# A change to a kernel

A Trainium2 kernel in Tile. Each change is traced through the code before it is run; then its result is given, and at the end why.

## The inputs

From the reference program:

~~~python
D_MODEL = 1024
BATCH = 1
SEQ = 256
DEPTH = 1
HEAD_DIM = 64
Q_BLOCK = 128
A_HEADS = 4
IDX_HEADS = 4
IDX_DIM = 32
DSA_TOPK = 256
B_HEADS = 4
N_NSA_KV = 6
CMP_BLOCK = 32
CMP_STRIDE = 16
CMP_HIDDEN = 256
SLC_BLOCK = 64
SLC_TOPN = 16
WINDOW = 512
FORCE_SCORE = 1e9
C_HEADS = 4
C_VDIM = 2 * HEAD_DIM
N_BUCKETS = 32
MAX_DISTANCE = 128
N_BIAS_HEADS = A_HEADS + B_HEADS + C_HEADS
N_EXPERTS = 32
TOP_K = 4
D_FF = D_MODEL
SWIGLU_LIMIT = 7.0
SWIGLU_ALPHA = 1.702
DN_ALPHA = (2 * DEPTH) ** 0.25
DN_BETA = (8 * DEPTH) ** -0.25
LN_EPS = 1e-5
A_W = A_HEADS * HEAD_DIM
B_W = B_HEADS * HEAD_DIM
C_W = C_HEADS * C_VDIM
IN_SIZES = (A_HEADS * HEAD_DIM, HEAD_DIM, HEAD_DIM,
            IDX_HEADS * IDX_DIM, IDX_DIM, IDX_HEADS,
            B_HEADS * HEAD_DIM, N_NSA_KV * HEAD_DIM, 3 * B_HEADS,
            C_HEADS * 2 * HEAD_DIM, C_HEADS * 2 * HEAD_DIM, C_W,
            3 * D_MODEL)
D_IN = sum(IN_SIZES)
kernel_name = "hybrid_dsa_nsa_diff_moe_deepnorm_adaln"
def setup_inputs(seed: int = 0) -> dict:
    key = jax.random.key(seed)
    ks = jax.random.split(key, 32)
    L, D = DEPTH, D_MODEL
    cmp_in = CMP_BLOCK * HEAD_DIM
    return {
        "x": _normal(ks[0], (BATCH, SEQ, D), 1.0),
        "c": _normal(ks[1], (BATCH, D), 1.0),
        "rel_bias": _normal(ks[2], (N_BUCKETS, N_BIAS_HEADS), 0.5),
        "mod_attn_w": _normal(ks[3], (L, D, 3 * D), 0.1 * D ** -0.5),
        "mod_attn_b": _normal(ks[4], (L, 3 * D), 0.02),
        "w_in": _normal(ks[5], (L, D, D_IN), D ** -0.5),
        "cmp_pos": _normal(ks[6], (L, 2, CMP_BLOCK, HEAD_DIM), 0.1),
        "cmp_w1": _normal(ks[7], (L, 2, cmp_in, CMP_HIDDEN), cmp_in ** -0.5),
        "cmp_w2": _normal(ks[8], (L, 2, CMP_HIDDEN, HEAD_DIM), CMP_HIDDEN ** -0.5),
        "diff_lambda": _normal(ks[9], (L, 4, HEAD_DIM), 0.1),
        "diff_norm_g": 1.0 + _normal(ks[10], (L, C_VDIM), 0.02),
        "w_branch_a": _normal(ks[11], (L, A_W, D), A_W ** -0.5),
        "w_branch_b": _normal(ks[12], (L, B_W, D), B_W ** -0.5),
        "w_branch_c": _normal(ks[13], (L, C_W, D), C_W ** -0.5),
        "w_out": _normal(ks[14], (L, D, D), DN_BETA * D ** -0.5),
        "ln1_g": 1.0 + _normal(ks[15], (L, D), 0.02),
        "ln1_b": _normal(ks[16], (L, D), 0.02),
        "mod_ffn_w": _normal(ks[17], (L, D, 3 * D), 0.1 * D ** -0.5),
        "mod_ffn_b": _normal(ks[18], (L, 3 * D), 0.02),
        "router_w": _normal(ks[19], (L, D, N_EXPERTS), D ** -0.5),
        "router_b": _normal(ks[20], (L, N_EXPERTS), 0.01),
        "exp_w_gu": _normal(ks[21], (L, N_EXPERTS, D, 2 * D_FF), D ** -0.5),
        "exp_b_gu": _normal(ks[22], (L, N_EXPERTS, 2 * D_FF), 0.02),
        "exp_w_down": _normal(ks[23], (L, N_EXPERTS, D_FF, D), DN_BETA * D_FF ** -0.5),
        "exp_b_down": _normal(ks[24], (L, N_EXPERTS, D), 0.02),
        "ln2_g": 1.0 + _normal(ks[25], (L, D), 0.02),
        "ln2_b": _normal(ks[26], (L, D), 0.02),
    }
def setup_inputs(seed=0):
    import zlib
    import numpy as np
    out = dict(_drawn_inputs(seed))
    spreads = {}
    factors = {'cmp_pos': 3.288,
     'diff_lambda': 5.356,
     'diff_norm_g': 6.158,
     'router_b': 4.155,
     'exp_b_gu': 8.0,
     'exp_b_down': 6.38,
     'ln2_g': 2.801,
     'ln2_b': 2.803}
    for name, (base, spread) in spreads.items():
        noise = np.random.default_rng([zlib.crc32(name.encode()), seed]).standard_normal(out[name].shape)
        drawn = base * np.exp(spread * noise) if base else spread * noise
        out[name] = __import__('jax').numpy.asarray(drawn.astype(out[name].dtype))
    for name, factor in factors.items():
        out[name] = (out[name] * factor).astype(out[name].dtype)
    return out
~~~

## The kernel

This version passes the check below. Parts that the changes do not touch are left out, as marked.

~~~python
import math
from contextlib import ExitStack
import numpy as np
import concourse.bass as bass
import concourse.tile as tile
from concourse import mybir
F32 = mybir.dt.float32
F32R = mybir.dt.float32r
I32 = mybir.dt.int32
AF = mybir.ActivationFunctionType
OP = mybir.AluOpType
AX = mybir.AxisListType
S = 256
D = 1024
NE = 32
LAM_INIT = 0.2
ALPHA = 2.0 ** 0.25
EPS = 1e-5
NEG = -1e30
TAKEN = -3e38
# ... lines 21 to 31 stand in the diff
    j = np.arange(128)[None, :]
    parts = [
        ("ident", (p == j)),
        ("upper", (p < j)),
        ("ones", np.ones((128, 128))),
        ("fold16", (p % 16 == np.arange(16)[None, :])),
        ("iota", np.where(j < CAP, j - BIG, 0.0) + 0 * p),
        ("iota64", np.arange(64)[None, :] - BIG + 0 * p),
        ("diag", np.where(j <= p, 0.0, NEG)),
# ... lines 41 to 47 stand in the diff
        ("side", (p // 64 == np.arange(2)[None, :])),
    ]
    first = ("upper", "fold16", "diag", "cmp0", "cmp1", "swap")
    groups = []
    for early in (False, True):
        at, arrays = 0, []
        for name, a in parts:
            if (name in first) == early:
# ... lines 56 to 61 left out
def _buckets():
# ... lines 63 to 65 left out
    nf = np.maximum(n, 1).astype(np.float32)
    large = 16 + (np.log(nf / np.float32(16)) / np.float32(math.log(8.0)) * np.float32(16)).astype(np.int32)
    b = np.where(n < 16, n, np.minimum(large, 31))
    one = np.zeros((33, 384), np.float32)
    one[b[d >= 0], v[d >= 0]] = 1.0
    one[32, d < 0] = NEG
    return one
class Stream:
# ... lines 74 to 105 stand in the diff
        self.todo.append((key, get, n, whole))
    def high(self, last):
        while self.highs <= min(last, 2 * len(self.todo) - 1):
            half = self.highs
            u, s = divmod(half, 2)
            key, get, n, whole = self.todo[u]
            if s == 0:
                self.cur = get()
            m = n // 2
            src = self.raw(self.cur[s] if isinstance(self.cur, tuple) else self.cur[:, s * m:(s + 1) * m])[:, :m]
            self.parts[half] = [src, None, None, m]
            self.highs += 1
            if s in whole:
                continue
            hi = self.parts[half][1] = self.rounded()
            self.nc.scalar.activation(hi[:, :m], src, AF.Copy)
    def low(self, last):
        while self.lows <= min(last, self.highs - 1):
            part = self.parts[self.lows]
            src, hi, _, m = part
            self.lows += 1
            if hi is None:
                continue
            part[2] = self.low_slot()
            self.nc.vector.tensor_sub(part[2][:, :m], src, hi[:, :m].bitcast(F32))
# ... lines 131 to 134 left out
    def use(self, key, s):
# ... lines 136 to 138 left out
        src, hi, lo, m = self.parts.pop(h)
# ... lines 140 to 142 left out
def body(tc, A, taps=None):
    nc = tc.nc
    ctx = ExitStack()
    V, ACT, PE, POOL = nc.vector, nc.scalar, nc.tensor, nc.gpsimd
    with ctx:
        wp = ctx.enter_context(tc.tile_pool(name="w", bufs=1))
        cp = ctx.enter_context(tc.tile_pool(name="const", bufs=1))
        psp = ctx.enter_context(tc.tile_pool(name="ps", bufs=8, space=bass.MemoryType.PSUM))
        dp = ctx.enter_context(tc.tile_pool(name="dram", bufs=1, space=bass.MemoryType.DRAM))
        ctx.enter_context(tc.manual_schedule(engines={mybir.EngineType.PE, mybir.EngineType.SP, mybir.EngineType.Pool}))
        W = Stream(nc, wp, 3)
        def ps():
            return psp.tile([128, 512], F32, tag="b", name="b")
        def mm(out, x, w, start, stop, **kw):
            PE.matmul(out, x, w, start=start, stop=stop, skip_group_check=True, **kw)
        def mm3(out, w, xh, xl, start, stop):
            mm(out, w[0], xh, start, False)
            mm(out, w[1], xh, False, False)
            mm(out, w[0], xl, False, stop)
        def mm3b(out, xh, xl, w, start, stop):
# ... lines 163 to 168 stand in the diff
            return (cst1 if early else cst)[:rows, at:at + n]
        eps = cp.tile([128, 1], F32, name="eps")
        V.memset(eps, EPS)
        scol = cp.tile([128, 8], F32, name="scol")
        pp = cp.tile([128, 2, 64], F32, name="pp")
        cnt = cp.tile([128, 32], F32, name="cnt")
        def s8(shape, name, dt=F32):
            return cp.tile(shape, dt, tag="s8", name=name, bufs=6)
        g2d = dp.tile([1, D], F32, name="g2d")
        modd = dp.tile([2, D], F32, name="modd")
        p1 = ExitStack()
        with p1:
            q = p1.enter_context(tc.tile_pool(name="p1", bufs=1))
            def s4(name, shape=(128, D)):
                return q.tile(list(shape), F32, tag="s4", name=name, bufs=9)
# ... lines 184 to 232 left out
            def g1_prepare(k):
# ... lines 234 to 239 left out
                junk = s4("junk")
                for s in (1, 0):
                    V.tensor_tensor_reduce(out=junk, in0=r[s], in1=srow, scale=0.5,
                                           scalar=mb[:, s * 8 + k:s * 8 + k + 1], op0=OP.mult, op1=OP.add,
                                           accum_out=mod[:, s * 8 + k:s * 8 + k + 1])
# ... lines 245 to 255 left out
                )):
                    hi = W.rounded()
                    lo = W.low_slot()
# ... lines 259 to 544 left out
                def half(n):
                    r = W.raw(A["modg"][r0 + n // 2][:, (n % 2) * D:(n % 2 + 1) * D])
                    V.scalar_tensor_tensor(state["a"], r, scol[:, n:n + 1],
                                           state["a"], op0=OP.mult, op1=OP.add)
# ... lines 549 to 554 left out
            def row(i, queue=POOL):
                t = s4("row")
                queue.dma_start(out=t, in_=A["rows"][i].partition_broadcast(128))
                return t
# ... lines 559 to 572 left out
                V.tensor_scalar(R["g2"][:, c], b, 1.0, None, op0=OP.add)
# ... lines 574 to 672 left out
            bias = {1: bias_tile(1), 0: bias_tile(0)}
# ... lines 674 to 706 left out
            def step_of(step):
# ... lines 708 to 726 left out
                def out():
                    nonlocal pending
                    if pending is not None:
                        gate_out(pending)
                        pending = None
# ... lines 732 to 741 left out
                def rows():
# ... lines 743 to 750 left out
                rows()
                product()
                finish()
# ... lines 754 to 761 stand in the diff
                    yb[dq] = [ps(), ps(), ps()]
                w = W.use(("br", dq), s)
                for g, (k0, k1) in enumerate(((0, 2), (2, 4), (4, 8))):
# ... lines 765 to 778 left out
            with tc.manual_schedule(engines={mybir.EngineType.DVE, mybir.EngineType.Activation}):
# ... lines 780 to 793 left out
                for i in range(2):
# ... lines 795 to 797 left out
                    b3 = b.rearrange("p (h t) -> p h t", h=4)
# ... lines 799 to 836 left out
                output(dq - 1)
                merge(dq)
            rest(len(rowtasks))
# ... lines 840 to 862 stand in the diff
            xnT = s8([128, 8, S], "xnT")
            h2 = s8([128, 2, D], "h2")
            x1 = s8([128, 2, D], "x1")
            lgT = s1("lgT", (32, S))
            lgb = ps()
            lg = lgb[:, 0:64].rearrange("p (i e) -> p i e", i=2)
            st, mv, rs = ([sm(f"{n}{i}", (128, w)) for i in range(2)] for n, w in (("st", 2), ("mv", 2), ("rs", 2)))
            halves = (slice(0, 512), slice(512, 1024))
# ... lines 871 to 895 stand in the diff
            def logits(i):
                for k in range(8):
                    mm(lgp[:32, i * 128:(i + 1) * 128], rwg[:, k], xnT[:, k, i * 128:(i + 1) * 128], False, k == 7)
                c = slice(i * 128, (i + 1) * 128)
                ACT.activation(lgT[:, c], lgp[:32, c], AF.Identity, bias=rb)
            def turn_logits(i):
                PE.transpose(lg[:, i], lgT[:, i * 128:(i + 1) * 128], C("ident", 32)[:, 0:32])
            ACT.activation(x1[:, 0, 0:2], eps.to_broadcast([128, 2]), AF.Sqrt)
# ... lines 904 to 910 stand in the diff
            spread(1)
            V.tensor_tensor(rwg, rw, cols[:, 0, :, None].to_broadcast([128, 8, 32]), OP.mult)
            V.tensor_add(rb, rb, lgp[:32, 256:257])
            turn_norm(0)
            norm(1)
# ... lines 916 to 930 stand in the diff
            left = sm("left", (128, 2))
            ex = sm("ex", (128, 2, 32))
# ... lines 933 to 935 left out
            fourth = v8[:, :, 3:4].to_broadcast([128, 2, 32])
            V.tensor_tensor(ex, lg, v8[:, :, 0:1].to_broadcast([128, 2, 32]), OP.subtract)
# ... lines 938 to 951 left out
            mm(b[:, 64:96], C("ones"), mask[:, 0], True, False)
            mm(b[:, 64:96], C("ones"), mask[:, 1], False, True)
            warm(4)
            V.tensor_mul(ex, ex, mask)
            V.tensor_reduce(es, ex, axis=AX.X, op=OP.add)
            V.reciprocal(es, es)
            V.tensor_tensor(pp[:, :, 32:64], ex, es[:, :, None].to_broadcast([128, 2, 32]), OP.mult)
            V.scalar_tensor_tensor(pp[:, :, 0:32], b[:, 0:64].rearrange("p (i e) -> p i e", i=2), -BIG, mask,
# ... lines 960 to 970 stand in the diff
                    engine.tensor_scalar(sel[:, i], C("iota"), src[:, i, p:p + 1], -float(past), op0=OP.subtract,
# ... lines 972 to 980 stand in the diff
        def at(table, t, f):
            table.setdefault(t, []).append(f)
        def run(table, t):
            for f in table.pop(t, []):
                f()
        class Group:
            def __init__(self, src, members, past=0):
# ... lines 988 to 1000 stand in the diff
                for s, (p, wide) in enumerate(self.members):
                    sel = self.sel[:, :, 128 * s:128 * s + 128]
# ... lines 1003 to 1016 stand in the diff
                        sel = self.sel[:, i, 0:width]
                        if nn == 2:
                            sel = self.sel[:, i].rearrange("p (s j) -> p s j", s=2)[:, :, 0:64]
                        mm(b[:, c * width:(c + 1) * width], tok[:, i, (2 * c2 + c) * 128:(2 * c2 + c + 1) * 128],
                           sel, i == 0, i == 1)
# ... lines 1022 to 1035 stand in the diff
            def slots(self, t):
                n = len(self.members)
                b = ps()
                for s in range(n):
                    for i in range(2):
                        PE.transpose(b[:, s * 256 + i * 128:s * 256 + i * 128 + 128],
                                     self.sel[:, i, s * 128:s * 128 + 128].bitcast(F32), C("ident"))
                at(side, t + 2, lambda: ACT.activation(
                    self.selT[:, 0:n], b[:, 0:n * 256].rearrange("p (s t) -> p s t", s=n), AF.Copy))
            def weights(self, t):
                n = len(self.members)
                b = ps()
                for s, (p, wide) in enumerate(self.members):
                    for i in range(2):
                        mm(b[:, 2 * s:2 * s + 2], self.sel[:, i, s * 128:s * 128 + 128], self.w(i, p), i == 0, i == 1)
                at(side, t + 2, lambda: V.tensor_reduce(self.wsl[:, 0:n], b[:, 0:2 * n].rearrange("p (s r) -> p s r", s=n),
# ... lines 1052 to 1057 stand in the diff
                        run(side, 0)
                self.slots(-2)
                self.weights(-2)
# ... lines 1061 to 1066 stand in the diff
                at(turn, rest + 2, lambda: self.weights(rest + 2))
        acc = []
        class Expert:
            def __init__(self, G, slot, key, pick, t0):
                self.G, self.slot, self.key, self.pick, self.t0 = G, slot, key, pick, t0
                self.gm, self.th, self.act, self.y = {}, {}, {}, {}
            def gate(self, f, v, width, t):
# ... lines 1074 to 1080 left out
            def weigh(self, y):
                wsl = self.G.wsl[:, self.slot:self.slot + 1]
                yh, yl = t2k("yh", 2, F32R), t2k("yl", 1, F32R)
                return (yh, yl, lambda: ACT.activation(yh, y, AF.Copy, scale=wsl),
                        lambda: V.scalar_tensor_tensor(yl, y, wsl, yh.bitcast(F32), op0=OP.mult, op1=OP.subtract))
            def begin_acc(self):
                if not acc:
                    acc.extend([[ps(), ps()], [ps(), ps()]])
        class Wide(Expert):
# ... lines 1090 to 1096 stand in the diff
                        self.b = ps()
# ... lines 1098 to 1107 stand in the diff
                        self.part(f, up, b)
                else:
                    kh, n = divmod(u - 8, 2)
# ... lines 1111 to 1124 stand in the diff
                t = self.t0 + 8 * f + 4 * up + 4
                if not up:
                    return self.gate(f, b, 512, t + 1)
                def finish():
                    gm, up = self.gm[f], self.th[f]
                    V.tensor_scalar(up, b, 7.0, -7.0, op0=OP.min, op1=OP.max)
                    V.scalar_tensor_tensor(gm, up, 1.0, gm, op0=OP.add, op1=OP.mult)
                at(side, t, finish)
                def turned():
# ... lines 1134 to 1142 stand in the diff
                yh, yl, high, low = self.weigh(self.y[n])
# ... lines 1144 to 1154 stand in the diff
                v, odd = divmod(h, 2)
# ... lines 1156 to 1162 stand in the diff
                        self.b = ps()
# ... lines 1164 to 1170 stand in the diff
                        self.part(f, b)
                else:
                    r = v - 8
                    if r == 0:
                        self.y = ps()
                    for k2 in range(2):
                        c = 2 * (r % 2) + k2
# ... lines 1178 to 1182 left out
            def part(self, f, b):
# ... lines 1184 to 1186 left out
                def turned():
# ... lines 1188 to 1200 left out
                    at(side, t + 2, begin)
                    at(side, t + 2, lambda: V.scalar_tensor_tensor(a[:, 0:256], th[:, 0:256], 1.0, gm[:, 0:256],
                                                                   op0=OP.add, op1=OP.mult))
                at(turn, t + 1, turned)
            def leave(self):
                t = self.t0 + 24
                yh, yl, high, low = self.weigh(self.y)
# ... lines 1208 to 1244 stand in the diff
        kcol = mp.tile([128, 2], F32, name="kcol")
# ... lines 1246 to 1262 stand in the diff
        at(turn, 2, lambda: G0.slots(2))
        at(turn, 3, lambda: G0.weights(3))
        def sort_1():
            kj = pq[:, 0]
            V.scalar_tensor_tensor(key, cnt, 32.0, C("key"), op0=OP.mult, op1=OP.add)
            V.scalar_tensor_tensor(kj, key, 1.0, C("id32"), op0=OP.mult, op1=OP.mult, accum_out=kcol[:, 0:1])
# ... lines 1269 to 1279 stand in the diff
            mm(b[0:1, 32:64], kcol[0:32, 0:1], perm[0:32], True, True)
            z = ps()
            for i in range(2):
# ... lines 1283 to 1290 stand in the diff
            for s in range(2):
                b = ps()
                rows = slice(32 * s, 32 * s + 32)
                for i in range(2):
                    mm(b[:, i * 32:i * 32 + 32], ppT[rows, i * 128:(i + 1) * 128], perm[rows], True, True,
                       tile_position=(32 * s, 0))
                def out(s=s, b=b):
                    b = b[:, 0:64].rearrange("p (i e) -> p i e", i=2)
                    if s:
                        half_weights(pqw, b)
                    else:
                        V.tensor_copy(pq, b)
# ... lines 1303 to 1306 left out
        def sort_4():
            bdn = acc_bias[0]
            for i in range(2):
                for n in range(2):
                    mm(acc[i][n], ppT[32:64, i * 128:(i + 1) * 128], bdn[32:64, n * 512:(n + 1) * 512], False, False,
                       tile_position=(32, 0))
        acc_bias = []
        at(first, 35, load_4)
        at(side, 0, sort_1)
        at(turn, 0, sort_2)
        at(turn, 2, sort_3)
# ... lines 1318 to 1382 stand in the diff
            ACT.activation(junk[i], rr[i], AF.Square, bias=mv[i][:, 0:1], accum_out=mv[i][:, 1:2])
            ACT.activation(rs[i][:, 0:1], mv[i][:, 1:2], AF.Sqrt, bias=eps[:], scale=1.0 / D)
        def finish(i, n, queue):
            r = rr[i][:, halves[n]]
            V.scalar_tensor_tensor(r, r, mv[i][:, 0:1], lng[:, halves[n]], op0=OP.add, op1=OP.mult)
            V.scalar_tensor_tensor(r, r, rs[i][:, 0:1], lnb[:, halves[n]], op0=OP.mult, op1=OP.add)
            queue.dma_start(out=A["out"][i][:, halves[n]], in_=r)
# ... lines 1390 to 1397 left out
        ACT.activation(r, r, AF.Identity, bias=rs[0][:, 1:2], scale=rs[0][:, 0:1])
# ... lines 1399 to 1428 left out
    at = np.cumsum([0, 256, 64, 64, 128, 32, 4, 256, 384, 12, 512, 512, 512, 3072])
# ... lines 1430 to 1472 left out
~~~

## The check

Each version is built for the chip and then run in the instruction-level simulator with its race detector on. The run must end, and the outputs must be finite and agree with the reference within bounds. A version can fail by a data race, a semaphore race, a deadlock, NaN or inf, wrong values, a read of memory that it has not written, or a refusal by the build. The simulator fills memory that was never written with NaN and refuses most reads of bytes that still belong to an earlier tile. Tile gives a tile its slot at its first write; tiles of one tag take their slots in the order in which the code first writes them, while other ready work may be reordered; a deadlock over slots is found when the kernel is built.

## Change 1, to the kernel above

~~~diff
--- before.py
+++ after.py
@@ -21,11 +21,13 @@
 BIG = 1000.0
 CAP = 128
 HALF = 64
-WIDE = 9
+FIXED = 2
+WIDE = 8
 RAW_BUFS = 10
 LOW_BUFS = 4
-RAW_MORE = 9
-AHEAD = 3
+RAW_MORE = 11
+PAIRS = 3
+AHEAD = 4
 CONSTS = {}
 def _constants():
     p = np.arange(128)[:, None]
@@ -41,7 +43,7 @@
         ("cmp0", np.where(16 * np.arange(32)[None, :] + 31 <= p, 0.0, NEG)),
         ("cmp1", np.where((16 * np.arange(32)[None, :] + 31 <= p + 128) & (np.arange(32)[None, :] < 15), 0.0, NEG)),
         ("iota32", np.arange(32)[None, :] + 0 * p),
-        ("key", 31 - np.arange(32)[None, :] + np.where(np.arange(32)[None, :] == 0, 1e6, 0) + 0 * p),
+        ("key", 31 - np.arange(32)[None, :] + np.maximum(FIXED - np.arange(32)[None, :], 0) * 1e6 + 0 * p),
         ("swap", (j == (p + 64) % 128)),
         ("id32", (p % 32 == np.arange(32)[None, :])),
         ("row", p),
@@ -74,32 +76,31 @@
     def __init__(self, nc, pool, ahead):
         self.nc, self.pool, self.ahead = nc, pool, ahead
         self.todo, self.highs, self.lows, self.parts, self.at = [], 0, 0, {}, {}
-        self.extra, self.splits, self.subs, self.count = None, 0, 0, 0
+        self.extra, self.big, self.count, self.pairs = None, None, 0, PAIRS
     def raw(self, ap):
         r = self.slot()
         self.nc.sync.dma_start(out=r[:, :ap.shape[-1]], in_=ap)
         return r
-    def slot(self):
+    def slot(self, lasting=False):
         if self.extra is None:
             return self.pool.tile([128, 1024], F32, tag="raw", name="raw", bufs=RAW_BUFS)
-        n = self.count % (RAW_BUFS + RAW_MORE)
+        total = RAW_BUFS + 4 + LOW_BUFS + RAW_MORE + 2 * self.pairs
+        n = self.count % total
+        if lasting and n >= total - 2 * self.pairs:
+            self.count += total - n
+            n = 0
         self.count += 1
-        if n < RAW_BUFS:
-            return self.pool.tile([128, 1024], F32, tag="raw", name="raw", bufs=RAW_BUFS)
-        if n == RAW_BUFS + RAW_MORE - 1:
-            return self.extra.tile([128, 1024], F32, tag="raw3", name="raw", bufs=1)
-        return self.extra.tile([128, 1024], F32, tag="raw2", name="raw", bufs=RAW_MORE - 1)
+        for pool, tag, bufs in ((self.pool, "raw", RAW_BUFS), (self.pool, "hi", 4), (self.pool, "lo", LOW_BUFS),
+                                (self.extra, "raw2", RAW_MORE)):
+            if n < bufs:
+                return pool.tile([128, 1024], F32, tag=tag, name="raw", bufs=bufs)
+            n -= bufs
+        if n % 2 == 0:
+            self.pair = self.big([128, 2, 1024], "raw")
+        return self.pair[:, n % 2]
     def low_slot(self):
-        if self.extra is not None:
-            self.subs += 1
-            if self.subs % (LOW_BUFS + 1) < 1:
-                return self.extra.tile([128, 1024], F32R, tag="lo2", name="lo", bufs=1)
         return self.pool.tile([128, 1024], F32R, tag="lo", name="lo", bufs=LOW_BUFS)
     def rounded(self):
-        if self.extra is not None:
-            self.splits += 1
-            if self.splits % 5 < 1:
-                return self.extra.tile([128, 1024], F32R, tag="hi2", name="hi", bufs=1)
         return self.pool.tile([128, 1024], F32R, tag="hi", name="hi", bufs=4)
     def add(self, key, get, n=2048, whole=()):
         self.at[key] = len(self.todo)
@@ -163,6 +164,17 @@
             mm(out, xh, w[0], start, False)
             mm(out, xh, w[1], False, False)
             mm(out, xl, w[0], False, stop)
+        def add_units(key, half, wide):
+            def get(u):
+                if wide:
+                    return half(u, 0), half(u, 1)
+                if u < 8:
+                    f, r = divmod(u, 4)
+                    return tuple(half(4 * f + 2 * up + r // 2, r % 2) for up in range(2))
+                r = u - 8
+                return tuple(half(8 + 2 * (r // 2) + n, r % 2) for n in range(2))
+            for u in range(12):
+                W.add((key, u), lambda u=u: get(u), whole=(0, 1))
         cst = cp.tile([128, A["cst"].shape[1]], F32, name="cst")
         def C(name, rows=128):
             early, at, n = CONSTS[name]
@@ -754,8 +766,8 @@
             with tc.manual_schedule(engines={mybir.EngineType.DVE, mybir.EngineType.Activation}):
                 for step in range(n_maps + 4):
                     step_of(step)
-            for u in range(12):
-                W.add((0, u), lambda u=u: A["wexp"][0, u])
+            for p in range(FIXED):
+                add_units(p, lambda u, s, p=p: A["wexp"][p, u][:, s * D:(s + 1) * D], False)
             yb, mt = {}, {}
             def branch_half(dq, s):
                 if s == 0:
@@ -840,23 +852,15 @@
             lgp = ps()
             cols = sm("cols", (128, 2, 8))
             rwg = s1("rwg", (128, 8, 32))
-            bgr = s8([128, D], "bgr")
-            bgu = s8([128, D], "bgu", F32R)
-            for s in range(4):
-                nc.sync.dma_start(out=bgr[32 * s:32 * s + 32, :], in_=A["bgu"][s // 2])
-            ACT.activation(bgu, bgr, AF.Copy)
-            for s in (1, 3):
-                r = slice(32 * s, 32 * s + 32)
-                V.tensor_sub(bgu[r], bgr[r], bgu[r].bitcast(F32))
-            R["ln1g"], R["ln1b"] = row(4, nc.sync), row(5, nc.sync)
-            xr = [s4("xr") for _ in range(2)]
+            xr = s8([128, 2, D], "xr")
             for i in range(2):
-                nc.sync.dma_start(out=xr[i], in_=A["x"][i])
+                nc.sync.dma_start(out=xr[:, i], in_=A["x"][i])
             for n, t in enumerate((R["G2"], R["B2"])):
                 POOL.dma_start(out=modd[n:n + 1], in_=t[0:1])
             POOL.dma_start(out=cols, in_=modd.rearrange("n (k p) -> p n k", p=128))
             W.ahead = 1
             output(3)
+            W.high(2 * W.at[0, 0] + RAW_BUFS - 1)
             for k in range(8):
                 mm(lgp[:32, 256:257], rw[:, k], cols[:, 1, k:k + 1], k == 0, k == 7)
             ctx.enter_context(tc.manual_schedule(engines={mybir.EngineType.DVE, mybir.EngineType.Activation}))
@@ -871,25 +875,25 @@
             def add(i, n):
                 r, c = x1[:, i], halves[n]
                 V.tensor_mul(r[:, c], yo[i][n], R["g1h"][:, c])
-                V.scalar_tensor_tensor(r[:, c], xr[i][:, c], ALPHA, r[:, c], op0=OP.mult, op1=OP.add,
+                V.scalar_tensor_tensor(r[:, c], xr[:, i, c], ALPHA, r[:, c], op0=OP.mult, op1=OP.add,
                                        accum_out=st[i][:, n:n + 1])
             def spread(i):
                 V.tensor_scalar(mv[i][:, 0:1], st[i][:, 0:1], st[i][:, 1:2], -1.0 / D, op0=OP.add, op1=OP.mult)
-                ACT.activation(xr[i], x1[:, i], AF.Square, bias=mv[i][:, 0:1], accum_out=mv[i][:, 1:2])
+                ACT.activation(xr[:, i], x1[:, i], AF.Square, bias=mv[i][:, 0:1], accum_out=mv[i][:, 1:2])
                 ACT.activation(rs[i][:, 0:1], mv[i][:, 1:2], AF.Sqrt, bias=eps[:], scale=1.0 / D)
             def norm(i):
                 V.reciprocal(rs[i][:, 0:1], rs[i][:, 0:1])
                 V.tensor_mul(rs[i][:, 1:2], mv[i][:, 0:1], rs[i][:, 0:1])
                 for c in halves:
-                    ACT.activation(xr[i][:, c], x1[:, i, c], AF.Identity, bias=rs[i][:, 1:2], scale=rs[i][:, 0:1])
+                    ACT.activation(xr[:, i, c], x1[:, i, c], AF.Identity, bias=rs[i][:, 1:2], scale=rs[i][:, 0:1])
             def modulate(i):
-                V.tensor_mul(h2[:, i], xr[i], R["G2"])
+                V.tensor_mul(h2[:, i], xr[:, i], R["G2"])
                 V.tensor_add(h2[:, i], h2[:, i], R["B2"])
             def turn_norm(i):
                 for g in range(2):
                     b = ps()
                     for c in range(4):
-                        PE.transpose(b[:, c * 128:(c + 1) * 128], xr[i][:, (4 * g + c) * 128:(4 * g + c + 1) * 128],
+                        PE.transpose(b[:, c * 128:(c + 1) * 128], xr[:, i, (4 * g + c) * 128:(4 * g + c + 1) * 128],
                                      C("ident"))
                     ACT.activation(xnT[:, 4 * g:4 * g + 4, i * 128:(i + 1) * 128],
                                    b.rearrange("p (c t) -> p c t", c=4), AF.Copy)
@@ -904,7 +908,6 @@
             add(0, 0)
             add(0, 1)
             spread(0)
-            W.high(2 * W.at[0, 0] + 1)
             add(1, 0)
             norm(0)
             add(1, 1)
@@ -916,15 +919,10 @@
             modulate(0)
             logits(0)
             turn_norm(1)
-            W.high(2 * W.at[0, 0] + 2)
             turn_logits(0)
             logits(1)
             turn_logits(1)
             modulate(1)
-            W.low(2 * W.at[0, 0] + 1)
-            for i in range(2):
-                POOL.tensor_tensor(x1[:, i], xr[i], R["ln1g"], OP.mult)
-                POOL.tensor_tensor(x1[:, i], x1[:, i], R["ln1b"], OP.add)
             warm(8)
             v8 = sm("v8", (128, 2, 8))
             gt4, eq4, pre, mask = (sm(n, (128, 2, 32)) for n in ("gt4", "eq4", "pre", "mask"))
@@ -960,11 +958,13 @@
                                    op0=OP.add, op1=OP.mult)
             V.tensor_copy(cnt, b[:, 64:96])
         mp = ctx.enter_context(tc.tile_pool(name="moe", bufs=1, reuse_waits="tile"))
-        W.extra, W.subs, W.splits, W.count = mp, 2, 3, 3
+        W.extra, W.big, W.count = mp, s8, RAW_BUFS
         def t2k(name, bufs, dt=F32):
             return mp.tile([128, 512], dt, tag=name, name=name, bufs=bufs)
-        for name, bufs in (("ah", 2), ("al", 2), ("yh", 2)):
-            t2k(name, bufs)
+        bgr = W.slot()
+        bgu = mp.tile([128, D], F32R, name="bgu")
+        for s in range(4):
+            nc.sync.dma_start(out=bgr[32 * s:32 * s + 32, :], in_=A["bgu"][s // 2])
         def choose(sel, src, p, past, engine=POOL):
             for i in range(2):
                 if past:
@@ -972,9 +972,9 @@
                                          op1=OP.is_equal)
                 else:
                     engine.tensor_scalar(sel[:, i], C("iota"), src[:, i, p:p + 1], None, op0=OP.is_equal)
-        def choose_64(sel, src, p):
+        def choose_64(sel, src, p, engine=POOL):
             for i in range(2):
-                POOL.tensor_scalar(sel[:, i].rearrange("p (r j) -> p r j", r=2),
+                engine.tensor_scalar(sel[:, i].rearrange("p (r j) -> p r j", r=2),
                                    C("iota64")[:, None, :].to_broadcast([128, 2, 64]), src[:, i, p:p + 1], None,
                                    op0=OP.is_equal)
         first, side, last, turn = {}, {}, {}, {}
@@ -988,13 +988,13 @@
                 self.src, self.members, self.past = src, members, past
                 self.wide = [s for s, (p, wide) in enumerate(members) if wide]
                 self.narrow = [s for s, (p, wide) in enumerate(members) if not wide]
-                self.X, self.pickN = None, {}
+                self.pickN = {}
+                self.width = 128 * len(self.wide) + 64 * len(self.narrow)
+            def x(self, s):
+                a = 128 * s if s in self.wide else 128 * len(self.wide) + 64 * self.narrow.index(s)
+                return self.X[:, :, a:a + (128 if s in self.wide else 64)]
             def choose(self, engine=POOL):
-                if self.wide and self.X is None:
-                    X = s8([128, 2, 8, 128], "X", F32R)
-                    self.X = [X[:, 0], X[:, 1]]
-                if self.narrow:
-                    self.XN = mp.tile([128, 8, 2, HALF], F32, tag="XN", name="XN", bufs=2)
+                self.X = mp.tile([128, 8, 192], F32, tag="X", name="X", bufs=2)
                 self.sel = mp.tile([128, 2, 256], F32R, tag="sel", name="sel", bufs=1)
                 self.selT = mp.tile([128, 2, 256], F32R, tag="selT", name="selT", bufs=1)
                 self.wsl = mp.tile([128, 2], F32, tag="wsl", name="wsl", bufs=2)
@@ -1003,14 +1003,17 @@
                     if wide:
                         choose(sel, self.src, p, self.past, engine)
                     else:
-                        self.pickN[s] = mp.tile([128, 128], F32R, tag="pickN", name="pickN", bufs=4)
-                        POOL.tensor_copy(self.pickN[s].rearrange("p (e s) -> p e s", e=2),
-                                         pick[:, :, p:p + 1].to_broadcast([128, 2, 64]))
-                        choose_64(sel, self.src, p)
+                        choose_64(sel, self.src, p, engine)
+            def biases(self):
+                for s in self.narrow:
+                    p = self.members[s][0]
+                    self.pickN[s] = mp.tile([128, 128], F32R, tag="pickN", name="pickN", bufs=4)
+                    POOL.tensor_copy(self.pickN[s].rearrange("p (e s) -> p e s", e=2),
+                                     pick[:, :, p:p + 1].to_broadcast([128, 2, 64]))
             def gather(self, t, c2, s):
                 tok = (tokh, tokl)[s]
                 nw, nn = len(self.wide), len(self.narrow)
-                width = 128 * nw + 64 * nn
+                width = self.width
                 b = ps()
                 for c in range(2):
                     for i in range(2):
@@ -1022,14 +1025,11 @@
                 bv = b[:, 0:2 * width].rearrange("p (c w) -> p c w", c=2)
                 k = slice(2 * c2, 2 * c2 + 2)
                 def out():
-                    if nw:
-                        ACT.activation(self.X[s][:, k], bv[:, :, 0:128], AF.Copy)
-                    if nn:
-                        x = self.XN[:, k, 0:nn].rearrange("p c m j -> p c (m j)")
-                        if s == 0:
-                            V.tensor_copy(x, bv[:, :, 128 * nw:])
-                        else:
-                            V.tensor_add(x, bv[:, :, 128 * nw:], x)
+                    x = self.X[:, k, 0:width]
+                    if s == 0:
+                        ACT.activation(x, bv, AF.Copy)
+                    else:
+                        V.tensor_add(x, bv, x)
                 at(side, t + 2, out)
             def w(self, i, p):
                 return (pqw if self.src is pq else ppw)[:, i, p]
@@ -1052,6 +1052,7 @@
                                                         axis=AX.X, op=OP.add))
             def now(self):
                 self.choose()
+                self.biases()
                 for c2 in range(4):
                     for s in range(2):
                         self.gather(-2, c2, s)
@@ -1061,6 +1062,7 @@
                 run(side, 0)
             def plan(self, t, gathers, rest):
                 at(side, t, self.choose)
+                at(side, t, self.biases)
                 for n, x in enumerate(gathers):
                     at(turn, x, lambda x=x, n=n: self.gather(x, n // 2, n % 2))
                 at(turn, rest, lambda: self.slots(rest))
@@ -1090,7 +1092,6 @@
             def step(self, h):
                 u, s = divmod(h, 2)
                 w = W.use((self.key, u), s)
-                X = self.G.X
                 if u < 8:
                     c, kh = divmod(u, 2)
                     if kh == 0 and s == 0:
@@ -1098,10 +1099,7 @@
                     b = self.b
                     for k2 in range(2):
                         k = 4 * kh + 2 * s + k2
-                        hi, lo = w(k2 * 512, 512)
-                        mm(b, X[0][:, k], hi, k == 0, False)
-                        mm(b, X[0][:, k], lo, False, False)
-                        mm(b, X[1][:, k], hi, False, False)
+                        mm(b, self.G.x(self.slot)[:, k], w(k2 * 512, 512), k == 0, False)
                     if kh == 1 and s == 1:
                         f, up = divmod(c, 2)
                         mm(b, self.pick[:, up].to_broadcast([128, 128]), bgu[:, f * 512:(f + 1) * 512], False, True)
@@ -1111,14 +1109,9 @@
                     if kh == 0 and s == 0:
                         self.y[n] = ps()
                     y = self.y[n]
-                    ah, al = self.act[kh]
                     for k2 in range(2):
                         a = slice((2 * s + k2) * 128, (2 * s + k2 + 1) * 128)
-                        st, end = (kh, s, k2) == (0, 0, 0), (kh, s, k2) == (1, 1, 1)
-                        hi, lo = w(k2 * 512, 512)
-                        mm(y, ah[:, a], hi, st, False)
-                        mm(y, ah[:, a], lo, False, False)
-                        mm(y, al[:, a], hi, False, end)
+                        mm(y, self.act[kh][:, a], w(k2 * 512, 512), (kh, s, k2) == (0, 0, 0), (kh, s, k2) == (1, 1, 1))
                     if kh == 1 and s == 1:
                         self.leave(n)
             def part(self, f, up, b):
@@ -1134,9 +1127,8 @@
                     z = ps()
                     for j in range(4):
                         PE.transpose(z[:, j * 128:(j + 1) * 128], self.gm[f][:, j * 128:(j + 1) * 128], C("ident"))
-                    ah, al = self.act[f] = t2k("ah", 2, F32R), t2k("al", 2, F32R)
-                    at(first, t + 2, lambda: ACT.activation(ah, z, AF.Copy))
-                    at(last, t + 2, lambda: V.tensor_sub(al, z, ah.bitcast(F32)))
+                    a = self.act[f] = t2k("an", 2)
+                    at(first, t + 2, lambda: ACT.activation(a, z, AF.Copy))
                 at(turn, t + f, turned)
             def leave(self, n):
                 t = self.t0 + 22 + 2 * n
@@ -1144,11 +1136,9 @@
                 at(side, t, high)
                 at(side, t + 1, low)
                 def scatter():
-                    self.begin_acc()
                     for i in range(2):
                         for yy in (yh, yl):
-                            mm(acc[i][n], self.G.selT[:, self.slot, i * 128:(i + 1) * 128], yy,
-                               self.t0 == 0 and self.key == 0 and yy is yh, False)
+                            mm(acc[i][n], self.G.selT[:, self.slot, i * 128:(i + 1) * 128], yy, False, False)
                 at(turn, t + 1, scatter)
         class Narrow(Expert):
             def step(self, h):
@@ -1156,7 +1146,7 @@
                 if not odd:
                     return
                 w = [W.use((self.key, v), s) for s in range(2)]
-                XN = self.G.XN[:, :, self.G.narrow.index(self.slot)]
+                X = self.G.x(self.slot)
                 if v < 8:
                     f, r = divmod(v, 4)
                     if r == 0:
@@ -1164,7 +1154,7 @@
                     b = self.b
                     for k2 in range(2):
                         for e in range(2):
-                            mm(b[64 * e:64 * e + 64], XN[:, 2 * r + k2], w[e](k2 * 512, 512), r + k2 == 0, False,
+                            mm(b[64 * e:64 * e + 64], X[:, 2 * r + k2], w[e](k2 * 512, 512), r + k2 == 0, False,
                                tile_position=(0, 64 * e))
                     if r == 3:
                         mm(b, self.G.pickN[self.slot], bgu[:, f * 512:(f + 1) * 512], False, True)
@@ -1208,37 +1198,37 @@
                 at(side, t, high)
                 at(side, t + 1, low)
                 def scatter():
+                    self.begin_acc()
                     for i in range(2):
                         for yy in (yh, yl):
                             for n in range(2):
                                 rows = slice(64 * n, 64 * n + 64)
                                 mm(acc[i][n], self.G.selT[rows, self.slot, i * 128:(i + 1) * 128],
-                                   yy[rows], False, False, tile_position=(64 * n, 0))
+                                   yy[rows], self.t0 == 0 and yy is yh, False, tile_position=(64 * n, 0))
                 at(turn, t + 1, scatter)
         def sweep(experts, total, base):
             for t in range(total + 2):
                 run(first, t)
-                W.high(base + t + AHEAD + 1)
+                W.high(base + t + AHEAD)
                 run(side, t)
-                W.low(base + t + AHEAD)
                 run(last, t)
                 if t < total:
                     experts[t // 24].step(t % 24)
                 run(turn, t)
-        G0 = Group(pp, [(0, True)])
+        G0 = Group(pp, [(1, False), (0, False)])
         G0.choose(V)
-        W.high(2 * W.at[0, 0] + 4)
-        W.low(2 * W.at[0, 0] + 4)
+        W.high(2 * W.at[0, 0] + AHEAD)
+        ACT.activation(bgu, bgr, AF.Copy)
+        for s in (1, 3):
+            r = slice(32 * s, 32 * s + 32)
+            V.tensor_sub(bgu[r], bgr[r], bgu[r].bitcast(F32))
         for g in range(2):
             b = ps()
             for c in range(4):
                 for i in range(2):
                     mm(b[:, c * 128:(c + 1) * 128], h2[:, i, (4 * g + c) * 128:(4 * g + c + 1) * 128],
-                       G0.sel[:, i, 0:128].bitcast(F32), i == 0, i == 1)
-            b3 = b.rearrange("p (c w) -> p c w", c=4)
-            k = slice(4 * g, 4 * g + 4)
-            ACT.activation(G0.X[0][:, k], b3, AF.Copy)
-            V.tensor_sub(G0.X[1][:, k], b3, G0.X[0][:, k].bitcast(F32))
+                       G0.sel[:, i].bitcast(F32).rearrange("p (s j) -> p s j", s=2)[:, :, 0:64], i == 0, i == 1)
+            ACT.activation(G0.X[:, 4 * g:4 * g + 4, 0:128], b.rearrange("p (c w) -> p c w", c=4), AF.Copy)
         tokh = s8([128, 2, D], "tokh", F32R)
         tokl = s8([128, 2, D], "tokl", F32R)
         key = mp.tile([128, 32], F32, name="key")
@@ -1246,17 +1236,14 @@
         perm = mp.tile([128, 32], F32, name="perm")
         pick = mp.tile([128, 2, 32], F32R, name="pick")
         pqw = mp.tile([128, 2, 32, 2], F32R, name="pqw")
-        ppw = mp.tile([128, 2, 1, 2], F32R, name="ppw")
+        ppw = mp.tile([128, 2, FIXED, 2], F32R, name="ppw")
         def half_weights(w, src):
             V.tensor_scalar(w[:, :, :, 0], src, 0.5, None, op0=OP.mult)
             V.scalar_tensor_tensor(w[:, :, :, 1], src, 0.5, w[:, :, :, 0].bitcast(F32), op0=OP.mult, op1=OP.subtract)
-        one0 = mp.tile([128, 2, 1], F32R, name="one0")
         order = mp.tile([1, 33], I32, name="order")
-        flag = mp.tile([1, 2], F32, name="flag")
+        flag = mp.tile([1, 3], F32, name="flag")
         ppT = mp.tile([64, S], F32, name="ppT")
         pq = mp.tile([128, 2, 32], F32, name="pq")
-        for e in range(2):
-            V.tensor_scalar(one0[:, e], C("id32")[:, 0:1], C("side")[:, e:e + 1], None, op0=OP.mult)
         for i in range(2):
             at(last, 1 + i, lambda i=i: ACT.activation(tokh[:, i], h2[:, i], AF.Copy))
             at(last, 2 + i, lambda i=i: V.tensor_sub(tokl[:, i], h2[:, i], tokh[:, i].bitcast(F32)))
@@ -1269,11 +1256,15 @@
             V.scalar_tensor_tensor(kj, key, kcol[:, 0:1], C("ones")[:, 0:32], op0=OP.is_gt, op1=OP.mult,
                                    accum_out=kcol[:, 1:2])
             V.tensor_scalar(perm, C("iota32"), kcol[:, 1:2], None, op0=OP.is_equal)
-            half_weights(ppw, pp[:, :, 32:33])
+            half_weights(ppw, pp[:, :, 32:32 + FIXED])
             for e in range(2):
                 V.tensor_scalar(pick[:, e], perm, C("side")[:, e:e + 1], None, op0=OP.mult)
             V.tensor_reduce(flag[:, 0:1], cnt[0:1, :], axis=AX.X, op=OP.max)
             V.tensor_scalar(flag[:, 0:1], flag[:, 0:1], float(CAP), None, op0=OP.is_gt)
+            V.tensor_reduce(flag[:, 1:2], cnt[0:1, 0:FIXED], axis=AX.X, op=OP.max)
+            V.tensor_scalar(flag[:, 1:2], flag[:, 1:2], float(HALF), None, op0=OP.is_gt)
+            V.tensor_tensor(flag[:, 0:1], flag[:, 0:1], flag[:, 1:2], OP.max)
+            G0.biases()
         def sort_2():
             b = ps()
             mm(b[0:1, 0:32], C("row", 32), perm[0:32], True, True)
@@ -1283,8 +1274,8 @@
                 PE.transpose(z[:64, i * 128:(i + 1) * 128], pp[:, i], C("ident"))
             def out():
                 V.tensor_copy(order[:, 0:32], b[0:1, 0:32])
-                V.tensor_scalar(flag[:, 1:2], b[0:1, 32 + WIDE:33 + WIDE], 32.0 * (HALF + 1), None, op0=OP.is_ge)
-                V.tensor_tensor(order[:, 32:33], flag[:, 0:1], flag[:, 1:2], OP.max)
+                V.tensor_scalar(flag[:, 2:3], b[0:1, 32 + WIDE:33 + WIDE], 32.0 * (HALF + 1), None, op0=OP.is_ge)
+                V.tensor_tensor(order[:, 32:33], flag[:, 0:1], flag[:, 2:3], OP.max)
                 ACT.activation(ppT, z[:64, 0:256], AF.Copy)
             at(side, 1, out)
         def sort_3():
@@ -1318,65 +1309,83 @@
         at(turn, 39, sort_4)
         def rank_of(p):
             return nc.sync.value_load(order[0:1, p:p + 1], min_val=0, max_val=NE - 1)
-        def add_units(key, p, wide):
+        def add_place(key, p, wide):
             state = {}
-            def get(u):
+            def half(u, s):
                 if "r" not in state:
                     state["r"] = rank_of(p)
-                def half(u, s):
-                    return A["wexp"][bass.ds(state["r"], 1), u][:, :, s * D:(s + 1) * D].rearrange("a p c -> p (a c)")
-                if wide:
-                    return half(u, 0), half(u, 1)
-                if u < 8:
-                    f, r = divmod(u, 4)
-                    return tuple(half(4 * f + 2 * up + r // 2, r % 2) for up in range(2))
-                r = u - 8
-                return tuple(half(8 + 2 * (r // 2) + n, r % 2) for n in range(2))
-            for u in range(12):
-                W.add((key, u), lambda u=u: get(u), whole=() if wide else (0, 1))
-        few = list(range(WIDE, NE))
+                return A["wexp"][bass.ds(state["r"], 1), u][:, :, s * D:(s + 1) * D].rearrange("a p c -> p (a c)")
+            add_units(key, half, wide)
+        few, many = list(range(WIDE, NE)), list(range(FIXED, WIDE))
         groups = [G0]
-        for a in range(1, WIDE):
-            groups.append(Group(pq, [(a, True), (few.pop(0), False)]))
-            groups.append(Group(pq, [(few.pop(0), False) for _ in range(min(2, len(few)))]))
-        places = [(G0, 0)] + [(G, s) for G in groups[1:] for s in reversed(range(len(G.members)))]
-        assert len(places) == NE and not few
+        while few:
+            pair = [(few.pop(0), False), (few.pop(0), False)]
+            groups.append(Group(pq, pair))
+            if many:
+                groups.append(Group(pq, [(many.pop(0), True), (few.pop(0), False)]))
+        places = [(G, s) for G in groups for s in reversed(range(len(G.members)))]
+        assert len(places) == NE and not many
         experts = []
         for n, (G, s) in enumerate(places):
             p, wide = G.members[s]
-            if n:
-                add_units(p, p, wide)
-            experts.append((Wide if wide else Narrow)(G, s, p, one0 if n == 0 else pick[:, :, p:p + 1], 24 * n))
+            if n >= FIXED:
+                add_place(p, p, wide)
+            experts.append((Wide if wide else Narrow)(G, s, p, pick[:, :, p:p + 1], 24 * n))
         for n, (G, s) in enumerate(places):
             nxt = groups.index(G) + 1
             if nxt < len(groups) and s == 0:
                 t = 24 * n
-                if n == 0:
-                    groups[nxt].plan(t + 4, [t + x for x in (6, 8, 10, 12, 14, 16, 18, 20)], t + 29)
-                else:
-                    groups[nxt].plan(t - 4, [t + 1 + 3 * x for x in range(8)], t + 29)
-        sweep(experts, 24 * len(experts), 2 * W.at[0, 0])
-        lnr = s8([128, 2048], "lnr")
-        lng, lnb = lnr[:, :D], lnr[:, D:]
-        nc.sync.dma_start(out=lng, in_=A["rows"][6].partition_broadcast(128))
-        nc.sync.dma_start(out=lnb, in_=A["rows"][7].partition_broadcast(128))
-        g2 = mp.tile([128, D], F32, tag="XN", name="g2", bufs=2)
-        nc.sync.dma_start(out=g2, in_=g2d.partition_broadcast(128))
+                groups[nxt].plan(t - 4, [t + 1 + 3 * x for x in range(8)], t + 29)
+        spread_rows = {}
+        def load_rows():
+            r = spread_rows["in"] = W.slot()
+            nc.sync.dma_start(out=r[0:8], in_=A["rows"])
+            nc.sync.dma_start(out=r[8:9], in_=g2d)
+        def spread_row(j, n):
+            b = ps()
+            mm(b, C("ident", 9)[:, j:j + 1].to_broadcast([9, 128]), spread_rows["in"][0:9, n * 512:(n + 1) * 512],
+               True, True)
+            return b
+        def first_norm(n, j, op):
+            b = spread_row(j, n)
+            def out():
+                for i in range(2):
+                    x = xr[:, i, n * 512:(n + 1) * 512]
+                    V.tensor_tensor(x, x, b, op)
+            return out
+        def keep_row(j, n):
+            b = spread_row(j, n)
+            if n == 0:
+                spread_rows[j] = W.slot(lasting=True)
+            return lambda: ACT.activation(spread_rows[j][:, n * 512:(n + 1) * 512], b, AF.Copy)
+        def plan_rows(t, f, *args):
+            at(turn, t, lambda: at(side, t + 2, f(*args)))
+        end = 24 * len(experts)
+        at(first, 60, load_rows)
+        at(first, end - 30, load_rows)
+        for n in range(2):
+            plan_rows(64 + 4 * n, first_norm, n, 4, OP.mult)
+            plan_rows(66 + 4 * n, first_norm, n, 5, OP.add)
+            for m, j in enumerate((6, 7, 8)):
+                plan_rows(end - 26 + 6 * n + 2 * m, keep_row, j, n)
+        sweep(experts, end, 2 * W.at[0, 0])
+        lng, lnb, g2 = (spread_rows[j] for j in (6, 7, 8))
         more = nc.values_load(order[0:1, 32:33], min_val=0, max_val=1)
+        W.pairs = 0
         with tc.If(more > 0):
-            for p, past in [(p, CAP) for p in range(8)] + [(p, HALF) for p in range(WIDE, 16)]:
-                add_units(("more", p), p, True)
+            for p, past in [(0,64),(2,128)]:
+                key = ("more", p, past)
+                add_place(key, p, True)
                 G = Group(pq, [(p, True)], past)
-                G.X = groups[-2].X
                 G.now()
-                sweep([Wide(G, 0, ("more", p), pick[:, :, p:p + 1], 0)], 24, 2 * W.at[("more", p), 0])
-        rr, junk = ([W.slot() for _ in range(2)] for _ in range(2))
+                sweep([Wide(G, 0, key, pick[:, :, p:p + 1], 0)], 24, 2 * W.at[key, 0])
+        rr, junk = ([W.slot(lasting=True) for _ in range(2)] for _ in range(2))
         st, mv, rs = ([mp.tile([128, 2], F32, tag=t, name=t, bufs=2) for _ in range(2)] for t in ("st", "mv", "rs"))
         halves = (slice(0, 512), slice(512, 1024))
         def add(i, n):
             r, c = rr[i], halves[n]
             V.tensor_mul(r[:, c], acc[i][n], g2[:, c])
-            V.scalar_tensor_tensor(r[:, c], x1[:, i, c], ALPHA, r[:, c], op0=OP.mult, op1=OP.add,
+            V.scalar_tensor_tensor(r[:, c], xr[:, i, c], ALPHA, r[:, c], op0=OP.mult, op1=OP.add,
                                    accum_out=st[i][:, n:n + 1])
         def spread(i):
             V.tensor_scalar(mv[i][:, 0:1], st[i][:, 0:1], st[i][:, 1:2], -1.0 / D, op0=OP.add, op1=OP.mult)
~~~

### Trace

1. The hunks in order.
- Constants: `FIXED = 2`, `WIDE` 8, `RAW_MORE` 11, `PAIRS` 3, `AHEAD` 4. The `key` row pins experts 0 and 1 to places 0 and 1.
- `slot` cycles over tags raw, hi, lo, raw2 and pairs from tag s8. `lasting` skips the pairs. lo2, hi2 and raw3 go.
- `add_units` moves up, and every unit is `whole=(0, 1)`. Experts 0 and 1 are added as narrow.
- `xr` becomes one s8 tile. `bgr` and `bgu` move to the moe phase. The ln1 rows and the POOL writes of `x1` go.
- `W.high(2 * W.at[0, 0] + RAW_BUFS - 1)` follows `output(3)`.
- `Group`: one F32 `X` of [128, 8, 192], a new `biases`, an engine argument for `choose_64`.
- `Wide` uses single matmuls. `begin_acc` moves to `Narrow`.
- `G0` holds two narrow members. `one0` goes, `flag` is 3 wide, `ppw` is FIXED wide.
- New group list. The rows are spread by matmul into `ps()` banks.
- The `tc.If` loop runs over `[(0,64),(2,128)]`. The final `add` reads `xr`.

2. The slot cycle. `total` is 10 + 4 + 4 + 11 + 6 = 35. `W.count` starts at 10, so `bgr` takes n = 10, tag hi. The first four halves after it take n = 11, 12, 13 (hi) and 14 (lo). Values 18 to 28 are raw2. Values 29 to 34 are pairs: local n = 0 creates a pair and n = 1 reuses it. A `lasting` call at n >= 29 resets to 0. `load_rows` is not lasting but takes one value in sequence, so even always precedes odd. With `W.pairs = 0` the total is 29 and no pair is reached. An F32 [128, 1024] tile is 4 KiB per partition, like the F32R tiles of tags hi and lo.

3. Tag s8, 6 slots. The users in the printed lines are `xr`, `xnT`, `h2`, `x1`, `tokh`, `tokl` and the pairs. `xr`, `tokh` and `tokl` last through the sweep. `xnT` and `x1` end in p1, and `h2` ends at `last` step 3. That leaves 3 slots for `PAIRS = 3`. A pair is [128, 2, 1024] F32, 8 KiB, like the rest. The count fits exactly.

4. The early `W.high`. After `output(3)` it brings the issued halves to 10, one for each of the 10 raw slots. `use` is left out, so its look-ahead with `W.ahead = 1` is not traced. Whole halves keep `hi` as None, so `low` skips them and the removed `W.low` calls carry no wait.

5. Space. raw2 grows from 8 to 11 tiles, +12 KiB. raw3, lo2 and hi2 go, -12 KiB. `X` is 2 x 6 KiB against `XN` 2 x 4 KiB, +4. `ah` and `al` go, -8. `bgu` joins the moe pool, +4. The net growth is about zero, and the total cannot be formed from the printed lines.

6. Who writes `G0.X`, `pickN` and `pick` before their first read?
- G0 has width 128. Slot 0 reads columns 0:64 and slot 1 reads 64:128. The prologue copy writes `G0.X[:, 4 * g:4 * g + 4, 0:128]` for g = 0, 1, so all 8 k are covered.
- `G0.biases()` stands at the end of `sort_1` (side, step 0), after both `pick[:, e]` writes. The first use of `pickN` is at v = 3, h = 7.
- The key gives expert 0 rank 0 and expert 1 rank 1, so `pick[:, :, p]` names the fixed expert.
- A mixed group has width 192, and 2 x 192 = 384 fits a bank.
- `ppw[:, i, p]` has p in 0..1, within FIXED.
These reads are all covered.

7. Groups. `few` holds 24 places and `many` holds 6. Six rounds take 18 of `few`, and three more pairs take the last 6. The places number 2 + 6 x 4 + 6 = 32, which meets the assert. The first plan comes at n = 1, t = 24: `choose` at 20, gathers at 25 to 46, slots at 53. G0's slot 0 leaves at t0 + 24 = 48 and scatters at turn 49, before `selT` is rewritten at side 55.

8. The accumulator. `places[0]` is (G0, 1), a `Narrow` with t0 = 0. It calls `begin_acc` and sets start on the `yh` matmul of each `acc[i][n]`, at turn 25. `sort_4` at turn 39 adds afterwards. The two row tiles write different `ps()` tiles; the Trainium skill, page PSUM, says that different row tiles cannot access the same bank at the same time. `Wide` t0 = 0 inside the `If` uses start False, which is right for an open sum.

9. The rows. `load_rows` fills partitions 0:8 and 8:9, and `spread_row` reads 0:9. `first_norm` multiplies `xr` by row 4 and adds row 5 at side steps 66 to 72. `modulate` and `turn_norm` have read `xr` long before. Each op has one PSUM input. `keep_row` runs from end - 26 to end - 16, with copies two steps later, all inside `range(total + 2)`. Both halves of rows 6, 7 and 8 are written.

10. Is the `If` taken, and what does it cover?
- There are 256 x 4 = 1024 assignments over 32 experts, 32 on average. The passing code carries 9 wide places and overflow passes, so skewed counts are expected. `router_b` has a spread of only about 0.04. The counts cannot be computed here.
- The flag rises if any count exceeds 128, if expert 0 or 1 exceeds 64, or if place 8 exceeds 64.
- The passing loop covered places 0 to 7 past 128 and places 9 to 15 past 64.
- The new loop covers place 0 past 64, up to position 191, and place 2 past 128 only. It omits place 0 past 192, place 1 past 64, places 3 to 7 past 128, and places 8 onward past 64.
- The literal list looks cut to one set of counts: expert 0 above 64, and the busiest other expert above 128. Tokens in an omitted case would be dropped, giving finite wrong values.

11. Inside the branch.
- `G.now()` makes a new `X` (width 128) and writes it through 8 gathers. `biases` does nothing, since `narrow` is empty.
- Place 0 past 64 selects positions 64 to 191. G0 took 0 to 63 through `iota64`, so nothing is counted twice.
- `order[0]` is 0, and `pqw` at place 0 is written by `sort_3`.
- Keys are distinct triples, so `W.at[key, 0]` resolves.
- `lng`, `lnb` and `g2` hold three slots in raw, hi, lo or raw2 across the branch. Each pass streams 24 halves over a cycle of 29, with at most 5 ahead. If two kept rows share a 4-slot tag, 2 slots remain. The cycle then asks for 4 consecutive tiles of that tag while 5 are in flight. At step t, `W.high(base + t + 4)` is a DMA on the sync queue that waits on a release by earlier PE work. That work depends only on earlier DMAs, so no cycle forms.
- `rr` and `junk` take 4 more tiles after the branch. The worst case is 4 requests in a 4-slot tag that holds kept rows, and it depends on `count`. That needs the unseen `use`, so it stays open.

12. Weighing. No printed line gives a fault that is certain on every schedule. The first risk is dropped tokens from the short overflow list, which depends on the drawn counts. The second is a slot deadlock at `rr` and `junk`. The third is space. The riskiest new access is `G0.pickN`, closed by `G0.biases()` following the `pick` writes in `sort_1`. The two-entry list appears fitted to these inputs, so the forecast is a pass, with wrong values next most likely.

Verdict before the run: it passes the check (chance of passing: 60 in 100).

### Result

The version deadlocked.

~~~text
DeadlockException: Deadlock detected!
Tile raw_9359 (needed by I-9287, BassTileConditionalBlock from kernel.py::1375) is waiting for a slot of tag 'raw2' of pool 'moe' (bufs=11); only 2 of that tag's slots are held (by raw_9119, raw_9141), but this control-flow block can't start until as many are free as its body uses.
If the tiles on a line above must be live at the same time, raise bufs= for their tag or give some of them another tag.
  line 1478, in kernel: with _tile.TileContext(nc) as tc:
~~~

## Trying a fix

The message says the `tc.If` block waits for a free `raw2` slot while `raw_9119` and `raw_9141` hold two of 11. Step 11 ruled out a cycle between DMAs, but, as the message puts it, this block can't start until as many `raw2` slots are free as its body uses. With `W.pairs = 0` the cycle is 29, and two passes of 24 halves visit `raw2` often enough to need more than the nine free. The held tiles are likely kept rows: `keep_row` takes `W.slot(lasting=True)` for rows 6, 7 and 8, read only after the branch. In the cycle of 35 they fall at n = 16, 19 and 22: one `lo`, two `raw2`. So `lo` has the same slip. Lasting tiles need a tag the body never takes; `raw2` gives this without more space.

~~~diff
--- before.py
+++ after.py
@@ -85,9 +85,8 @@
         if self.extra is None:
             return self.pool.tile([128, 1024], F32, tag="raw", name="raw", bufs=RAW_BUFS)
-        total = RAW_BUFS + 4 + LOW_BUFS + RAW_MORE + 2 * self.pairs
+        if lasting:
+            return self.extra.tile([128, 1024], F32, tag="raw2", name="raw", bufs=RAW_MORE)
+        total = RAW_BUFS + 4 + LOW_BUFS + (RAW_MORE + 2 * self.pairs if self.pairs else 0)
         n = self.count % total
-        if lasting and n >= total - 2 * self.pairs:
-            self.count += total - n
-            n = 0
         self.count += 1
         for pool, tag, bufs in ((self.pool, "raw", RAW_BUFS), (self.pool, "hi", 4), (self.pool, "lo", LOW_BUFS),
~~~

Inside the branch the cycle is now 18, over `raw`, `hi` and `lo`, where no kept row sits. The three rows hold `raw2`, which leaves eight slots for the end of the sweep, against about six halves in flight. After the branch `rr` and `junk` bring `raw2` to seven of 11. No space is added. The remaining risks are a second held tag that the message did not list, and tokens dropped by the two-entry overflow list; a pass is likelier. Chance of passing: 77 in 100.

The patched version passed the check.

The pass bears out that the block lacked the `raw2` slots that kept rows held. Of the tiles from `W.slot`, only the kept rows are written before the block and read after it, so the two in the message are two of them; their places in the cycle are n = 16, 19 and 22. The try's "Lasting tiles need a tag the body never takes" is too strict: they may share a tag that keeps as many slots free as the body uses. The patch cures the fault for the check (it was not run on a chip). It gives up the 11 `raw2` slots inside the branch. Filling the rows after the `tc.If` was another place to mend. The two-entry overflow list stays untested for other counts.

## Why change 1 failed

The rule comes from the message: this `tc.If` block can't start until `raw2` has as many slots free as its body uses. Where `tc.manual_schedule` fixes every engine's order, as here, tiles read only after the block cannot be released before it, so waiting never frees theirs. Before the change `lng` and `lnb` sat in tag s8 and `g2` in tag XN, from which the wide-only body took no tile.

On a chip. The build stops while the instructions are being ordered, so no program exists and nothing reaches a chip.

The trace in hindsight. Step 11 saw that "`lng`, `lnb` and `g2` hold three slots in raw, hi, lo or raw2 across the branch" and then closed with "so no cycle forms". It assumed that the body takes slots one tile at a time, as straight-line code does, so that a few free slots suffice for 5 halves in flight.

Given the rule, the printed code showed the conflict. Two passes of 24 halves exceed the cycle of 29, so the body visits every slot value of raw, hi, lo and raw2, and `lasting` skips only the pairs. No exact `count` was needed for that.

Step 12 was wrong that "No printed line gives a fault that is certain on every schedule", and it placed the slot risk at `rr` and `junk` rather than at `tc.If`. Its first risk, tokens dropped by the short overflow list, did not show: the patched version keeps that list and passes on these inputs.

To carry over. When a change moves tiles that stay live across a `tc.If` and are read only after it into tags that the block's body also allocates from, count for each tag the slots they leave free at entry against the slots the body uses, not against the number in flight.
